# A change to a kernel

A Trainium2 kernel in Tile. Each change is traced through the code before it is run; then its result is given, and at the end why.

## The inputs

From the reference program:

~~~python
D_MODEL = 1024
BATCH = 1
SEQ = 512
DEPTH = 2
N_MIXERS = 2
N_A = (DEPTH + 1) // 2
N_B = DEPTH // 2
SSM_EXPAND = 2
D_INNER = SSM_EXPAND * D_MODEL
SSM_HEAD_DIM = 64
SSM_HEADS = D_INNER // SSM_HEAD_DIM
SSM_GROUPS = 8
SSM_HPG = SSM_HEADS // SSM_GROUPS
SSM_STATE = 128
CONV_K = 4
CONV_DIM = D_INNER + 2 * SSM_GROUPS * SSM_STATE
SSM_IN_DIM = D_INNER + CONV_DIM + SSM_HEADS
NORM_GROUP = D_INNER // SSM_GROUPS
CHUNK = 128
DT_MIN = 0.001
DT_MAX = 0.1
MLA_HEADS = 16
Q_LORA = 384
KV_LORA = 256
QK_NOPE = 64
QK_ROPE = 32
V_DIM = 64
QK_DIM = QK_NOPE + QK_ROPE
MLA_IN_DIM = Q_LORA + KV_LORA + QK_ROPE
ROPE_THETA = 10000.0
Q_BLOCK = 128
D_FF = 2816
EPS = 1e-6
DEPTH_2 = 1
HEAD_DIM = 64
BLOCK = 128
SWA_Q_HEADS = 8
SWA_KV_HEADS = 2
SWA_GROUP = SWA_Q_HEADS // SWA_KV_HEADS
WINDOW = 128
SWA_WIDTH = SWA_Q_HEADS * HEAD_DIM
KV_WIDTH = SWA_KV_HEADS * HEAD_DIM
LRU_WIDTH = D_MODEL // 4
LRU_BLOCKS = 8
LRU_BLOCK_W = LRU_WIDTH // LRU_BLOCKS
CONV_WIDTH = 4
LRU_C = 8.0
def setup_inputs(seed=0):
    out = dict(first_inputs(seed))
    for name, value in second_inputs(seed + 1).items():
        if name != "x":
            out[name + "_2"] = value
    return out
def setup_inputs(seed=0):
    import zlib
    import numpy as np
    out = dict(_drawn_inputs(seed))
    spreads = {}
    factors = {'mla_q_a_norm': 5.921,
     'mla_kv_a_norm': 3.462,
     'mla_q_norm': 5.507,
     'mla_k_norm': 5.454,
     'lru_ba_2': 64.0,
     'lru_bx_2': 50.66,
     'b_router_group_2': 18.292,
     'b_router_expert_2': 53.933,
     'norm_ffn_2': 2.84,
     'sinks_2': 3.836,
     'conv_b_2': 5.262}
    for name, (base, spread) in spreads.items():
        noise = np.random.default_rng([zlib.crc32(name.encode()), seed]).standard_normal(out[name].shape)
        drawn = base * np.exp(spread * noise) if base else spread * noise
        out[name] = jnp.asarray(drawn.astype(out[name].dtype))
    for name, factor in factors.items():
        out[name] = (out[name] * factor).astype(out[name].dtype)
    return out
~~~

## The kernel

This version passes the check below. Parts that the changes do not touch are left out, as marked.

~~~python
import numpy as np
from contextlib import ExitStack
import concourse.bass as bass
import concourse.tile as tile
from concourse import bacc, bass_utils, mybir
F32 = mybir.dt.float32
PE = mybir.EngineType.PE
F32R = mybir.dt.float32r
BF16 = mybir.dt.bfloat16
I32 = mybir.dt.int32
U32 = mybir.dt.uint32
AF = mybir.ActivationFunctionType
ALU = mybir.AluOpType
AX = mybir.AxisListType
PSUM = bass.MemoryType.PSUM
P = 128
S = 512
NT = S // P
D = 1024
DB = D // P
# ... lines 21 to 27 left out
def blk(i, n=P):
    return slice(i * n, (i + 1) * n)
# ... lines 30 to 34 left out
def col_unit(w):
    k = w.shape[0] // P
    return w.reshape(k, P, w.shape[1]).transpose(1, 0, 2).reshape(P, -1)
def row_units(w):
    return [col_unit(w[k:k + 2 * P, blk(dq, 512)]) for dq in range(2) for k in range(0, w.shape[0], 2 * P)]
def ffn_units(wg, wu, wd, parts=FF_HALVES):
    units = []
# ... lines 42 to 47 left out
def ssm_units(w_in, w_out):
    zdt = np.concatenate([w_in[:, :256], w_in[:, 6144:6176]], axis=1)
    units = [col_unit(zdt[blk(k, 512)]) for k in range(2)]
# ... lines 51 to 58 left out
class Stream:
# ... lines 60 to 88 left out
    def next(self, width, eng=None, pieces=1):
        raw = self.load(width)
        wh = self.pool.tile([P, max(width, 1024)], F32R, tag="wh", name="wh")
        wl = self.pool.tile([P, max(width, 1024)], F32R, tag="wl", name="wl")
        for i in range(pieces):
            c = blk(i, width // pieces)
            self.K.split(wh[:, c], wl[:, c], raw[:, c], eng)
        return wh, wl
class Kern:
# ... lines 98 to 102 left out
        self.ps = ep(name="ps", bufs=4, space=PSUM)
# ... lines 104 to 111 left out
    def pool(self, ctx, name, bufs=1, side=None):
        return ctx.enter_context(self.tc.tile_pool(name=name, bufs=bufs, reuse_waits="tile", side=side))
# ... lines 114 to 123 left out
        return self.ps.tile([P, S], F32, tag="ps", name=name)
# ... lines 125 to 145 left out
        for _ in range(3):
# ... lines 147 to 150 left out
    def rstd_cols(self, ssq, n, ps=None):
        nc, pool = self.nc, self.nrm
        ps = (ps or self.psum)("ps_ssq")
# ... lines 154 to 163 left out
        ps = (ps or self.psum)("ps_rb")
# ... lines 165 to 191 left out
    def ffn(self, x, wcols, st, bg=None):
        nc = self.nc
        with ExitStack() as ctx:
# ... lines 195 to 205 left out
            def hidden(pg, pu):
# ... lines 207 to 211 left out
                hh = act.tile([P, S], F32R, tag="ah", name="hh")
# ... lines 213 to 215 left out
            for f0, f1 in FF_HALVES:
                hs = []
# ... lines 218 to 231 left out
    def row_matmul(self, hs, st, evac, last=2):
        for _ in self.row_steps(len(hs), hs, st, evac, last):
            pass
    def row_steps(self, n, hs, st, evac, last=2):
# ... lines 236 to 256 left out
    def ssm(self, x, wcols, st, V, R):
        nc, C = self.nc, self.consts
        with ExitStack() as ctx:
            ctx.enter_context(self.tc.manual_schedule(engines={PE}))
            gtp = self.pool(ctx, "sgt", 16)
            gts, hs = [], []
            out = self.row_steps(16, hs, st, lambda d, p: nc.vector.tensor_add(x[d], x[d], p))
            def part(pool, b, hi, lo):
                hh = pool.tile([P, S], F32R, tag=hi, name="ghi")
# ... lines 266 to 284 left out
    def ssm_groups(self, ctx, gtp, gts, x, wcols, st, V, R):
        nc, C = self.nc, self.consts
        t1 = self.pool(ctx, "st1", 1)
        t2 = self.pool(ctx, "st2", 2)
# ... lines 289 to 298 left out
        def product(ps):
# ... lines 300 to 342 left out
        for _ in scan:
            yield
    def ssm_tables(self, t1, E, pz):
        nc, R, r = self.nc, E["R"], E["r"]
# ... lines 347 to 361 left out
    def ssm_decay(self, t1, E):
        nc, C, dta = self.nc, self.consts, E["dta"]
        W = NT * SH
        pa, pz, pt, pr = self.psum("pa"), self.psum("pz"), self.psum("pt"), self.psum("pr")
# ... lines 366 to 372 left out
        def perm(a):
# ... lines 374 to 381 left out
    def ssm_scan(self, g, t1, t2, gtp, gts, E):
        nc, C, V, R = self.nc, self.consts, E["V"], E["R"]
# ... lines 384 to 387 left out
        G = []
        for h in range(4):
# ... lines 390 to 392 left out
            nc.tensor.matmul(pR.rearrange("p (a b) -> p a b", b=P), C["identb"],
                             C["late"].unsqueeze(1).to_broadcast([P, NT, P]), start=False, stop=True)
            G.append(t1.tile([P, NT, P], F32, tag=f"G{h}", name=f"G{h}"))
# ... lines 396 to 487 left out
        T = lambda s: pool.tile([P, n], F32, tag=f"{tag}_{s}", name=f"{tag}_{s}")
        e, z, q, o = T("e"), T("z"), T("q"), T("o")
        nc.scalar.activation(e, v, AF.Abs)
        nc.scalar.activation(e, e, AF.Exp, scale=-1.0)
# ... lines 492 to 501 left out
MH, QD, HG = 16, 96, 4
def mla_units(w_in, w_q, w_kv, w_out):
    kv, cq = w_in[:, 384:], w_in[:, :384]
    units = [col_unit(cq[blk(k, 256)]) for k in range(4)]
# ... lines 506 to 511 left out
    nc, C = self.nc, self.consts
    with ExitStack() as ctx:
        per = self.pool(ctx, "mper", 1)
# ... lines 515 to 522 left out
        t2 = self.pool(ctx, "mt2", 2)
# ... lines 524 to 530 left out
    T = lambda n: pool.tile([P, NT, 16], F32, name=n)
# ... lines 532 to 549 left out
    T = lambda k: pool.tile([P, NT, n, 16], F32, tag=f"{tag}{k}", name=f"{tag}{k}")
# ... lines 551 to 569 left out
def mla_proj(self, t0, t1, t2, x, wcols, st, V, R, cs, qr, kn, v, ks):
    nc, C = self.nc, self.consts
# ... lines 572 to 576 left out
    parts = ((0, 384, (2, 2, 2, 2), ((0, 384),)), (384, 288, (3, 3, 2), ((384, 640), (640, 672))))
    rs = []
    cT = [None] * 5
    def latents(b0, b1):
        for b in range(b0, b1):
# ... lines 582 to 584 left out
            hh = self.xw.tile([P, S], F32R, tag=f"xh{b}", name=f"cth{b}")
# ... lines 586 to 615 left out
    def queries():
        for n in range(4):
# ... lines 618 to 637 left out
            nc.gpsimd.tensor_mul(qr[:, :, hd, :64], qr[:, :, hd, :64],
                                 hr[:, 0].unsqueeze(3).to_broadcast([P, NT, HG, 64]))
            yield
            self.rope(t1, qr[:, :, hd, 64:], qr[:, :, hd, 64:], qg, hr[:, 1], HG, "qro")
            yield
    queries = queries()
    for _ in range(4):
        next(queries)
    with self.tc.issue_after(last.ins if hasattr(last, "ins") else last):
        for _ in range(4):
            next(queries)
    for _ in range(4):
        next(queries)
    latents(3, 5)
    krp = t1.tile([P, NT, 32], F32, name="krp")
    self.rope(t1, krp.unsqueeze(2), prj[:, :, 640:].unsqueeze(2), kg, rs[1][:, 1].unsqueeze(2), 1, "kro")
# ... lines 654 to 656 left out
    for k in ks:
        nc.scalar.copy(k[64:], pk[:32])
    hs = t1.tile([P, 4, NT, HG], F32, name="hs")
    for n in range(4):
        pp = [self.pacc("ps_kv") for _ in range(NT)]
        w = st.next(1024)
# ... lines 663 to 667 left out
        for c in range(NT):
            pv = pp[c].rearrange("p (h d) -> p h d", d=P)
            nc.vector.tensor_copy(kn[:, c, hd], pv[:, :, :64])
            nc.scalar.copy(v[:, c, hd], pv[:, :, 64:])
        sk = t2.tile([P, NT, HG, 64], F32, tag="hsq", name="hsk")
        nc.scalar.square(sk, kn[:, :, hd])
        nc.vector.reduce_sum(hs[:, n], sk, axis=AX.X)
        nc.vector.tensor_scalar(hs[:, n], hs[:, n], 1.0 / 64, EPS, op0=ALU.mult, op1=ALU.add)
        kr = self.rsqrt(t2, hs[:, n].rearrange("p a b -> p (a b)"), NT * HG, "hk").rearrange("p (a b) -> p a b", a=NT)
        nc.gpsimd.tensor_mul(kn[:, :, hd], kn[:, :, hd], kr.unsqueeze(3).to_broadcast([P, NT, HG, 64]))
    return queries
def mla_attend(self, t2, t3, V, qr, kn, v, ks, gain, q, x, st):
    nc, C = self.nc, self.consts
    B, hs = {}, []
    def heads(h):
# ... lines 683 to 692 left out
        mx = t2.tile([P, NT], F32, tag="mx", name="mx")
        sm = t2.tile([P, NT], F32, tag="sm", name="sm")
        B[h] = dict(qT=qT, kT=kT, mx=mx, sm=sm)
    def scores(h, i):
        t, n = B[h], (i + 1) * P
        ps = self.pacc("ps_s")
        nc.tensor.matmul(ps[:, :n], t["qT"][:, blk(i)], t["kT"][:, :n], start=True, stop=False)
        nc.tensor.matmul(ps[:, blk(i)], C["identb"], C["causal"], start=False, stop=True)
        nc.vector.reduce_max(t["mx"][:, i:i + 1], ps[:, :n], axis=AX.X, negate=True)
        half = "a" if i < 2 else "b"
        pr = t3.tile([P, 256 if i < 2 else S], F32, tag="pr" + half, name="pr" + half)
        nc.scalar.activation(pr[:, :n], ps[:, :n], AF.Exp, bias=t["mx"][:, i:i + 1], accum_out=t["sm"][:, i:i + 1])
        t["pr", i] = pr
    def turn(h, i):
        t, n = B[h], (i + 1) * P
        pt = self.psum("ps_pT")
        for j in range(i + 1):
            nc.tensor.transpose(pt[:, blk(j)], t["pr", i][:, blk(j)], C["ident"])
        half = "a" if i < 2 else "b"
        pT = t3.tile([P, 256 if i < 2 else S], F32, tag="pT" + half, name="pT" + half)
        if i % 2:
            nc.scalar.copy(pT[:, :n], pt[:, :n])
        else:
            nc.vector.tensor_copy(pT[:, :n], pt[:, :n])
        t["pT", i] = pT
    def values(h, i):
        t = B[h]
        if i == 0:
            t["po"] = self.psum("ps_o")
        for j in range(i + 1):
            nc.tensor.matmul(t["po"][:, blk(i, 64)], t["pT", i][:, blk(j)], v[:, j, h], start=j == 0, stop=j == i)
# ... lines 724 to 726 left out
        nc.vector.reciprocal(ri, t["sm"])
# ... lines 728 to 730 left out
        nc.vector.tensor_mul(ob[:, :, h % 2], t["po"][:, :NT * 64].rearrange("p (a b) -> p a b", b=64),
                             ri.unsqueeze(2).to_broadcast([P, NT, 64]))
        del B[h]
    def turn_out(b):
# ... lines 735 to 737 left out
        hh = self.xw.tile([P, S], F32R, tag=f"xh{(b + 5) % 8}", name=f"oh{b}")
        hl = self.xw.tile([P, S], F32R, tag=f"xl{(b + 5) % 8}", name=f"ol{b}")
        self.split(hh, hl, p)
        hs.append((hh, hl))
    out = self.row_steps(8, hs, st, lambda d, p: nc.vector.tensor_add(x[d], x[d], p))
    N = MH * NT
    heads(0)
    for j in range(N + 6):
        h, i = divmod(j, NT)
        if j < N:
            scores(h, i)
        if i == 1 and h + 1 < MH:
            heads(h + 1)
        if 2 <= j < N + 2:
            turn(*divmod(j - 2, NT))
        if 3 <= j < N + 3:
            values(*divmod(j - 3, NT))
        if j % 8 == 5 and j > 8:
            turn_out(j // 8 - 1)
        next(q, None)
        if j >= N - 1 and j < N + 5:
            next(out)
    for _ in out:
        pass
for f in (mla, rope_tables, rope, rope_gains, mla_proj, mla_attend):
    setattr(Kern, f.__name__, f)
QPERM = (0, 4, 1, 5, 2, 6, 3, 7)
NE = 16
def hybrid_units(w_in, w_out):
    qa = np.concatenate([w_in[:, blk(h, 64)] for h in QPERM], axis=1)
    cols = lambda o: w_in[:, o:o + P]
    units = [col_unit(qa[:, blk(i)]) for i in range(4)] + [col_unit(cols(512))]
    tok = np.concatenate([w_in[:, 640:768], w_in[:, 1792:2052]], axis=1)
    units += [col_unit(tok[blk(i, 256)]) for i in range(4)]
    units += [col_unit(cols(o)) for o in (1280, 1408, 1536, 1664, 768, 1024, 896, 1152)]
    return units + [w_out[blk(k)] for k in range(DB)]
def moe_units(wg, wu, wd):
    units = []
    for e in range(NE + 1):
        if e < NE:
            w = np.concatenate([wg[e], wu[e]], axis=1)
            units += [col_unit(w[blk(k, 256)]) for k in range(4)]
        if e > 0:
            units += [wd[e - 1, blk(k)] for k in range(2)]
    return units
def modulation(self, V):
    nc, C = self.nc, self.consts
# ... lines 785 to 793 left out
    yield
    for j in range(6):
        acc = pool.tile([P, D], F32, tag="macc", name="macc", bufs=1)
        for k in range(DB):
            w = pool.tile([P, D], F32, tag="mraw", name="mraw", bufs=2)
# ... lines 799 to 803 left out
            yield
# ... lines 805 to 810 left out
        if j > 1:
            row = pool.tile([1, D], F32, tag="mrow", name="mrow", bufs=1)
# ... lines 813 to 817 left out
            if j == 4:
                gain = pool.tile([1, D], F32, tag="macc", name="mgain", bufs=1)
# ... lines 820 to 822 left out
        yield
def modulated(self, x, gain, shift, scale, T):
    nc, pool, C = self.nc, self.nrm, self.consts
    ssq = pool.tile([P, S], F32, tag="ssq", name="ssq")
    for d in range(DB):
        if d == 0:
            nc.scalar.square(ssq, x[d])
        else:
            sq = pool.tile([P, S], F32, tag="sq", name="sq", bufs=2)
            nc.scalar.square(sq, x[d])
            nc.vector.tensor_add(ssq, ssq, sq)
    g = T.hx.tile([P, DB], F32, tag="gmod", name="gmod")
    nc.vector.scalar_tensor_tensor(g, scale, 1.0, gain, op0=ALU.add, op1=ALU.mult)
    def turn(q, copy):
        for c in range(NT):
# ... lines 838 to 840 left out
            copy(T.x[:, c, blk(q, 512)], p)
    turn(0, nc.scalar.copy)
    r = self.rstd_cols(ssq, D, self.pacc)
    turn(1, nc.scalar.copy)
    dg = pool.tile([P, NT, P], F32, tag="sq", name="dg", bufs=2)
# ... lines 846 to 850 left out
    for d in range(DB):
        h = pool.tile([P, S], F32, tag="sq", name="hm", bufs=2)
        nc.vector.tensor_mul(h, x[d], rb)
        nc.scalar.activation(h, h, AF.Identity, scale=g[:, d:d + 1], bias=shift[:, d:d + 1])
# ... lines 855 to 857 left out
        out.append((hi, lo))
    return out
def hybrid(self, ctx_out, x, st, V, R, T):
    nc, C, m = self.nc, self.consts, self.mod
    with ExitStack() as ctx:
        ctx.enter_context(self.tc.manual_schedule(engines={PE}))
        self.route_start(T, V, R)
        T.hx = self.pool(ctx, "hx")
        T.x = T.hx.tile([P, NT, D], F32, name="xtok")
        first = [st.next(1024) for _ in range(3)]
        h = self.modulated(x, V["norm_mix"], m[:, 0:8], m[:, 8:16], T)
        with ExitStack() as c1:
            hs, w, rest = self.hybrid_mix(ctx, c1, first, h, st, V, R, T)
        self.hybrid_out(ctx, hs, w, rest, T)
def hybrid_mix(self, ctx, c1, first, h, st, V, R, T):
    nc, C = self.nc, self.consts
# ... lines 874 to 877 left out
    nc.scalar.dma_start(gate, self.modrow[0:1].to_broadcast([P, D]))
    qk = {}
    def product(ps):
        w = st.next(1024)
        p = ps("ps_in")
        for k in range(DB):
            self.mm3(p, (w[0][:, blk(k)], w[1][:, blk(k)]), h[k], k == 0, k == DB - 1)
            if k == 3:
                yield
        return p
    def whole(gen):
        while True:
            try:
                next(gen)
# ... lines 892 to 899 left out
    pp = [self.pacc("ps_q") for _ in first]
# ... lines 901 to 903 left out
    pp.append(whole(product(self.pacc)))
    qa = []
    for b, p in enumerate(pp):
        t = swp.tile([P, S], F32, name=f"qa{b}")
        nc.scalar.mul(t, p, 0.125)
        qa.append(t)
    ka = swp.tile([P, S], F32, name="ka")
    nc.scalar.copy(ka, whole(product(self.psum)))
    vt = fxp.tile([P, NT, 388], F32, name="vt")
    pv = [self.pacc("ps_v") for _ in range(NT)]
    for u in range(4):
        w = st.next(776)
        for k in range(2):
            for c in range(NT):
                self.mm3(pv[c][:, :388], (h[2 * u + k][0][:, blk(c)], h[2 * u + k][1][:, blk(c)]),
                         (w[0][:, blk(k, 388)], w[1][:, blk(k, 388)]), u + k == 0, u == 3 and k == 1)
    for c in range(NT):
        nc.scalar.copy(vt[:, c], pv[c][:, :388])
    ya = swp.tile([P, NT, 512], F32, name="ya")
    yc = T.hx.tile([P, NT, 256], F32, name="yc")
    hs = [None] * DB
    F = {}
    def parts(b):
        hs[b] = tuple(self.xw.tile([P, S], F32R, tag=f"x{n}{b}", name=f"y{n}{b}") for n in "hl")
# ... lines 928 to 941 stand in the diff
            nc.tensor.transpose(p[:, blk(c)], ya[:, c, blk(b)], C["ident"])
        self.split(*parts(b), p)
    ra = T.hx.tile([P, NT], F32, name="ass")
    rc = T.hx.tile([P, NT], F32, name="css")
    def done_a(i):
        nc.scalar.activation(att.tile([P, S], F32, tag="pr", name="asq"), ya[:, i], AF.Square, accum_out=ra[:, i:i + 1])
# ... lines 948 to 952 left out
    def done_c(i):
        s = rc[:, i:i + 1]
        nc.scalar.activation(att.tile([P, S], F32, tag="pr", name="csq")[:, :256], yc[:, i], AF.Square, accum_out=s)
# ... lines 956 to 958 left out
    def turn_c(i):
        p = self.psum("ps_yT")
        for b in range(2):
            nc.tensor.transpose(p[:, blk(b)], yc[:, i, blk(b)], C["ident"])
        for b in range(2):
            self.split(hs[6 + b][0][:, blk(i)], hs[6 + b][1][:, blk(i)], p[:, blk(b)])
    w = []
    def out_weights():
        swc.close()
        how = self.pool(ctx, "how", 3, side="right")
        for k in range(DB):
            raw = st.load(1024)
            if k < 6:
                pool = how if k > 2 else self.wp
                hi = pool.tile([P, 1024], F32R, tag="wh", name="oh")
                lo = pool.tile([P, 1024], F32R, tag="wl", name="ol")
                hl = [(hi[:, blk(q, 512)], lo[:, blk(q, 512)]) for q in range(2)]
            else:
                hl = [[self.xp.tile([P, 512], F32R, tag=f"x{4 * k - 24 + 2 * q + i}", name="ox") for i in range(2)]
                      for q in range(2)]
            nc.gpsimd.tensor_mul(raw, raw, gate)
            for q in range(2):
                self.scaled_split(*hl[q], raw[:, blk(q, 512)], V["out_gain"][:, k:k + 1])
            w.append(hl)
    units = self.swa_units(att, sml, qa, ka, vt, ab, R, ya, done_a)
    na = len(units)
# ... lines 985 to 995 stand in the diff
        if 2 <= j < n + 2:
# ... lines 997 to 1009 stand in the diff
    B = {}
    def unit(i, tt, j):
        n = P if i == 0 else 2 * P
        k0, nb = (i + 1) * P - n, n // P
        q0 = 4 * j + 2 * tt
        hh = slice(q0, q0 + 2)
        U = {}
        def scores():
            if q0 == 0:
                B[i] = {k: sml.tile([P, 8], F32, tag="a" + k, name="a" + k) for k in ("mx", "sm", "es")}
            b = B[i]
            ps = self.pacc("ps_s")
            rr = blk(j, 64)
            pv = ps[:, :2 * n].rearrange("p (a b) -> p a b", a=2)
            nc.tensor.matmul(pv, C["identb"], ab[:, hh, 256 - n:], start=True, stop=False)
            for t in range(2):
                nc.tensor.matmul(pv[:, t], qa[2 * tt + t][rr, blk(i)], ka[rr, k0:k0 + n], start=False, stop=t == 1)
            nc.vector.reduce_max(b["mx"][:, hh], pv, axis=AX.X)
            nc.vector.tensor_max(b["mx"][:, hh], b["mx"][:, hh], R["sinks"][:, hh])
            nc.vector.tensor_scalar(b["mx"][:, hh], b["mx"][:, hh], -1.0, None, op0=ALU.mult)
            U["pr"] = att.tile([P, S], F32, tag="pr", name="pr")
            for t in range(2):
                nc.scalar.activation(U["pr"][:, t * n:t * n + n], pv[:, t], AF.Exp, bias=b["mx"][:, q0 + t:q0 + t + 1],
                                     accum_out=b["sm"][:, q0 + t:q0 + t + 1])
        def turn():
            pt = self.psum("ps_pT")
            for a in range(2 * nb):
                nc.tensor.transpose(pt[:, blk(a)], U["pr"][:, blk(a)], C["ident"])
            U["pT"] = att.tile([P, S], F32, tag="pT", name="pT")
            (nc.scalar.copy if j else nc.vector.tensor_copy)(U["pT"][:, :2 * n], pt[:, :2 * n])
        def values():
            b = B[i]
            if q0 == 0:
                b["po"] = self.psum("ps_o")
            for t in range(2):
                for a in range(nb):
                    nc.tensor.matmul(b["po"][:, blk(q0 + t, 64)], U["pT"][:, blk(t * nb + a)],
                                     vt[:, i + 1 - nb + a, blk(j, 64)], start=a == 0, stop=a == nb - 1)
            if q0 < 6:
                return
            nc.vector.tensor_add(b["es"], b["mx"], R["sinks"])
            nc.scalar.activation(b["es"], b["es"], AF.Exp)
            nc.vector.tensor_add(b["sm"], b["sm"], b["es"])
            nc.vector.reciprocal(b["sm"], b["sm"])
            nc.vector.tensor_mul(y[:, i].rearrange("p (a b) -> p a b", b=64),
# ... lines 1055 to 1061 stand in the diff
    v = pool.tile([P, NT, 4], F32, name="foxv")
    nc.vector.tensor_add(v, vt[:, :, 384:], R["fox_bf"].unsqueeze(1).to_broadcast([P, NT, 4]))
    nc.vector.tensor_scalar(v, v, -1.0, None, op0=ALU.mult)
    sp = self.softplus(pool, v.rearrange("p a b -> p (a b)"), 4 * NT, "fx").rearrange("p (a b) -> p a b", b=4)
    F["R"] = rhs = pool.tile([P, S], F32R, name="foxr")
    base = pool.tile([P, S], F32, name="foxb")
# ... lines 1068 to 1072 left out
    F["L"] = [pool.tile([P, S], F32R, name=f"foxl{h}") for h in range(4)]
    def finish():
        pr = self.psum("ps_cumT")
        for c in range(NT):
            for k in range(c + 1):
                nc.tensor.matmul(pr[:4, blk(c)], sp[:, k], C["tri"] if k == c else C["ones"], start=k == 0, stop=k == c)
        nc.scalar.copy(rhs[:4], pr[:4])
        nc.vector.tensor_sub(rhs[32:36], pr[:4], rhs[:4].bitcast(F32))
        for a, b in ((64, 0), (96, 32)):
            nc.vector.tensor_scalar(base[a:a + 4], rhs[b:b + 4].bitcast(F32), -1.0, None, op0=ALU.mult)
        for h in range(4):
            nc.gpsimd.tensor_scalar(F["L"][h], base, C["sel"][:, h:h + 1].bitcast(F32), None, op0=ALU.mult)
    return finish
# ... lines 1086 to 1130 stand in the diff
    nc.scalar.dma_start(bd, self.aps["lru_w"])
    small = lambda n, w=2: pool.tile([P, w], F32, tag=n, name=n)
    hb, nl, s4 = small("lru_hb", 4), small("lru_nl"), small("lru_s4")
    nc.vector.tensor_scalar(hb, V["lru_b"], 0.5, None, op0=ALU.mult)
    nc.vector.tensor_scalar(nl, V["lru_lam"], -1.0, None, op0=ALU.mult)
    sp = self.softplus(pool, nl, 2, "lsp")
# ... lines 1137 to 1139 left out
    for b in range(2):
        xc = T(0)
        p = yield from product(self.pacc)
        w = lambda k: V["lru_conv_w"][:, 2 * k + b:2 * k + b + 1]
        nc.scalar.activation(xc, p, AF.Identity, scale=w(3), bias=V["lru_conv_b"][:, b:b + 1])
        for k in (2, 1, 0):
            s = 3 - k
            nc.vector.scalar_tensor_tensor(xc[:, s:], p[:, :S - s], w(k), xc[:, s:], op0=ALU.mult, op1=ALU.add)
        yield
# ... lines 1149 to 1159 stand in the diff
            pg = self.pacc("ps_gate")
            nc.tensor.matmul(pg, bd[:, 2 * q + b], xc, start=True, stop=True)
            t = T(1 + q)
            nc.scalar.activation(t, pg, AF.Tanh, scale=0.5, bias=hb[:, 2 * q + b:2 * q + b + 1])
            g.append(t)
        nc.vector.tensor_scalar(g[0], g[0], 1.0, s4[:, b:b + 1], op0=ALU.add, op1=ALU.mult)
        a = T(3)
        nc.scalar.activation(a, g[0], AF.Exp, scale=-1.0)
# ... lines 1168 to 1173 left out
        nc.vector.scalar_tensor_tensor(u, u, 0.5, g[1], op0=ALU.mult, op1=ALU.mult)
        if b == 0:
            nc.scalar.square(ssq, u)
        else:
            q = self.nrm.tile([P, S], F32, tag="sq", name="lsq", bufs=2)
            nc.scalar.square(q, u)
# ... lines 1180 to 1186 stand in the diff
    yield
    rb = self.to_rows(self.xp, r, "x0")
    for b in range(2):
        nc.vector.tensor_mul(out[b], out[b], rb)
        self.split(*parts(4 + b), out[b])
    yield
def hybrid_out(self, ctx, hs, w, rest, T):
    nc, C = self.nc, self.consts
# ... lines 1195 to 1197 left out
    t2 = self.pool(ctx, "ho2", 2)
    shift, gain = rows.tile([P, D], F32, name="shift_f"), rows.tile([P, D], F32, name="gain_f")
    nc.scalar.dma_start(shift, self.modrow[1:2].to_broadcast([P, D]))
    nc.scalar.dma_start(gain, self.modrow[2:3].to_broadcast([P, D]))
    ss, hx, xT, r = {}, {}, {}, {}
    def out(c, q):
        p = self.pacc("ps_out")
        for k in range(DB):
            self.mm3(p, (hs[k][0][:, blk(c)], hs[k][1][:, blk(c)]), w[k][q], k == 0, k == DB - 1)
            if k == 3:
                yield
        cols = blk(q, 512)
        xq = T.x[:, c, cols]
        nc.vector.tensor_add(xq, xq, p)
        if q == 0:
            ss[c] = t2.tile([P, 2], F32, tag="oss", name="oss")
            hx[c] = t2.tile([P, D], F32, tag="oh", name="oh")
        nc.scalar.activation(t1.tile([P, 512], F32, tag="osq", name="osq"), xq, AF.Square, accum_out=ss[c][:, q:q + 1])
        nc.gpsimd.tensor_mul(hx[c][:, cols], xq, gain[:, cols])
# ... lines 1217 to 1222 left out
    def turn(c, q):
# ... lines 1224 to 1227 left out
        T.turned = nc.scalar.copy(t, p).ins
    def route(c):
        h = hx.pop(c)
# ... lines 1231 to 1235 left out
        L = t2.tile([P, 20], F32, tag="oL", name="oL")
        nc.vector.scalar_tensor_tensor(L, p[:, :20], r[c], T.rc, op0=ALU.mult, op1=ALU.add)
        return self.route_chunk(t2, c, L, T)
    def go(gen):
        for _ in gen:
            pass
    for c in reversed(range(NT)):
        first = c == NT - 1
        o = out(c, 0)
        next(o)
        if not first:
            turn(c + 1, 1)
# ... lines 1248 to 1253 left out
        next(o)
        turn(c, 0)
        go(o)
    turn(0, 1)
    weights = route(0)
    self.route_ranks(T)
    T.found = self.route_token(T.pool, T, 0)
# ... lines 1261 to 1271 left out
def token_rstd(self, pool, x):
# ... lines 1273 to 1275 left out
    nc.scalar.activation(sq, x, AF.Square, accum_out=ss)
    nc.vector.tensor_scalar(ss, ss, 1.0 / D, EPS, op0=ALU.mult, op1=ALU.add)
    return self.rsqrt(pool, ss, 1, "tr")
def route_start(self, T, V, R):
    nc, C = self.nc, self.consts
    tile_ = T.pool.tile
    T.h = self.dram.tile([S, D], F32, name="expert_in")
    T.mask = tile_([P, NT, NE], BF16, name="emask")
    T.weight = tile_([P, NT, NE], F32, name="eweight")
    C["onesb"] = tile_([P, P], BF16, name="onesb")
    nc.gpsimd.memset(C["onesb"], 1.0)
    T.gate_f = tile_([P, D], F32, name="gate_f")
    nc.scalar.dma_start(T.gate_f, self.modrow[3:4].to_broadcast([P, D]))
    wr = tile_([P, DB, 20], F32, name="wr")
    nc.scalar.dma_start(wr, self.aps["w_router"])
    ps = self.psum("ps_rc")
    for k in range(DB):
        nc.tensor.matmul(ps[:, :20], self.mod[:, 16 + k:17 + k].to_broadcast([P, P]), wr[:, k],
                         start=k == 0, stop=k == DB - 1)
    T.rc = tile_([P, 20], F32, name="rc")
    nc.vector.tensor_add(T.rc, ps[:, :20], R["b_router"])
    gc = tile_([P, DB], F32, name="gain_c")
    nc.vector.scalar_tensor_tensor(gc, self.mod[:, 24:32], 1.0, V["norm_ffn"], op0=ALU.add, op1=ALU.mult)
    T.wg = tile_([P, DB, 20], F32, name="wg")
    nc.vector.tensor_mul(T.wg, wr, gc.unsqueeze(2).to_broadcast([P, DB, 20]))
    T.place = tile_([P, NT, NE, 2], BF16, name="eplace")
# ... lines 1302 to 1308 stand in the diff
def route_chunk(self, pool, c, L, T):
    nc, C = self.nc, self.consts
    t = lambda n, w=1: pool.tile([P, w], F32, tag="r" + n, name="r" + n)
    def top(src, tag, n):
        mx, oh, k = t(tag + "m"), t(tag + "o", n), t(tag + "k")
        nc.vector.reduce_max(mx, src, axis=AX.X)
        nc.vector.scalar_tensor_tensor(oh, src, mx, C["order"][:, 16 - n:], op0=ALU.is_ge, op1=ALU.mult)
        nc.vector.reduce_max(k, oh, axis=AX.X)
        nc.vector.tensor_scalar(oh, oh, k, None, op0=ALU.is_equal)
        return mx, oh
    gm, go = top(L[:, :4], "g", 4)
# ... lines 1320 to 1323 left out
    nc.vector.tensor_tensor(v(E), v(L[:, 4:]), off.unsqueeze(2).to_broadcast([P, 4, 4]), op=ALU.add)
# ... lines 1325 to 1328 left out
    def weights():
        nm, e, gp = t("nm"), t("ge", 4), t("gp")
        nc.vector.tensor_scalar(nm, gm, -1.0, None, op0=ALU.mult)
        nc.scalar.activation(e, L[:, :4], AF.Exp, bias=nm, accum_out=gp)
        p2, w1 = t("p2"), t("w1")
        nc.vector.tensor_sub(p2, m2, m1)
        nc.scalar.activation(p2, p2, AF.Exp)
# ... lines 1336 to 1343 left out
def route_ranks(self, T):
    nc, C = self.nc, self.consts
    tile_ = T.pool.tile
    ps = self.psum("ps_rank")
    for c in reversed(range(NT)):
        for k in reversed(range(c + 1)):
            nc.tensor.matmul(ps[:, blk(c, NE)], C["before"] if k == c else C["onesb"], T.mask[:, k],
                             start=k == c, stop=k == 0)
    for c in reversed(range(NT)):
        nc.tensor.matmul(ps[:, blk(NT, NE)], C["onesb"], T.mask[:, c], start=c == NT - 1, stop=c == 0)
    rank = tile_([P, NT, NE], F32, name="erank")
    pv = ps[:, :NT * NE].rearrange("p (a b) -> p a b", b=NE)
    nc.vector.scalar_tensor_tensor(rank, pv, 1.0, T.mask, op0=ALU.add, op1=ALU.mult)
    T.rank = rank
    T.count = ps
def route_most(self, T):
    nc = self.nc
    most = T.pool.tile([P, 1], F32, name="most")
    nc.vector.reduce_max(most, T.count[:, blk(NT, NE)], axis=AX.X)
    T.most = T.pool.tile([P, 1], I32, name="most_i")
    nc.vector.tensor_copy(T.most, most)
def route_table(self, T):
    nc = self.nc
    rest = T.pool.tile([P, NT, NE], F32, name="erest")
    nc.vector.tensor_copy(T.parts[:, :, :, 0], T.weight)
    nc.vector.tensor_sub(rest, T.weight, T.parts[:, :, :, 0])
    nc.vector.tensor_copy(T.parts[:, :, :, 1], rest)
    nc.vector.tensor_sub(rest, rest, T.parts[:, :, :, 1])
# ... lines 1372 to 1383 stand in the diff
    nc.vector.tensor_add(tok, tok, ps[:, 0:1])
# ... lines 1385 to 1394 stand in the diff
    res = self.pool(ctx, "eres", side="right")
    a = res.tile([P, NT, D], F32, name="x_out")
    nf = res.tile([P, D], F32, name="norm_final")
    nc.scalar.dma_start(nf, self.aps["gain_rows"][:, blk(1, D)].to_broadcast([P, D]))
    with ExitStack() as c0:
        wp = self.pool(c0, "ewp", 10)
        t2 = self.pool(c0, "et2", 2)
# ... lines 1402 to 1405 left out
        def fetch(e):
            rows[e] = t3.tile([P, D], F32, tag="hg", name="hg")
            off = bass.IndirectOffsetOnAxis(ap=T.src[:, e:e + 1], axis=0)
            return nc.gpsimd.indirect_dma_start(out=rows[e], out_offset=None, in_=T.h[:, :], in_offset=off).ins
        def turn(e):
            h = tuple(t2.tile([P, DB, P], F32R, tag=n, name=n) for n in ("eh", "el"))
            self.transpose_split(rows.pop(e), *h)
            return h
        def find(e):
            self.route_token(t2, T, e)
            fetch(e)
            self.route_weight(T, e)
        fetched = fetch(0)
# ... lines 1419 to 1430 stand in the diff
            if 0 < e < NE:
                pg = self.pacc("ps_gu")
                self.expert_in(st, h, pg, 0)
            if e > 0:
                sT = tuple(t2.tile([P, 2, P], F32R, tag=n, name=n) for n in ("eah", "eal"))
# ... lines 1436 to 1441 left out
            if e + 1 < NE:
                h = turn(e + 1)
            if e + 3 < NE:
                find(e + 3)
            if e > 0:
                y = self.expert_down(t3, st, sT, T)
            if e >= NE - 1:
                last.append(y)
            elif e > 0:
                nc.gpsimd.indirect_dma_start(out=self.expert_out[:, :], in_=y, in_offset=None, compute_op=ALU.add,
                                             out_offset=bass.IndirectOffsetOnAxis(ap=T.dst[:, e - 1:e], axis=0))
# ... lines 1453 to 1460 left out
def expert_add(self, t2, t3, ys, T, a):
    nc, C = self.nc, self.consts
    pT = t3.tile([P, D], F32R, tag="hg", name="permT").rearrange("p (a b c) -> p a b c", a=2, b=NT)
    for i, tok in enumerate(T.tok[-2:]):
        nc.vector.tensor_scalar(tok, tok, 1.0, None, op0=ALU.add)
        for c in range(NT):
            nc.vector.tensor_scalar(pT[:, i, c], C["iota"], float(P * c), tok, op0=ALU.add, op1=ALU.is_equal)
    hl = [[t2.tile([P, DB, P], F32R, tag=n, name=n).rearrange("p a b -> p (a b)") for n in ("eh", "el")] for _ in ys]
# ... lines 1469 to 1471 left out
    for c, q in ((0, 0), (1, 0), (0, 1), (1, 1), (2, 0), (2, 1), (3, 0), (3, 1)):
        p = self.psum("ps_y")
        for i in range(4):
            nc.tensor.matmul(p, pT[:, i // 2, c], hl[i // 2][i % 2][:, blk(q, 512)], start=i == 0, stop=i == 3)
        aq = a[:, c, blk(q, 512)]
        nc.vector.tensor_add(aq, aq, p)
def final(self, pool, a, nf, out):
    nc = self.nc
    o = []
    for i in range(0, NT, 2):
        ss = pool.tile([P, 2], F32, tag="fs", name="fs")
        for c in range(2):
            o.append(pool.tile([P, D], F32, tag=("ey", "hg")[c], name="fo"))
            nc.scalar.activation(o[-1], a[:, i + c], AF.Square, accum_out=ss[:, c:c + 1])
# ... lines 1486 to 1495 left out
def expert_in(self, st, h, pg, u0):
    for u in range(u0, u0 + 2):
        w = st.next(1024, self.nc.gpsimd if u % 2 else None)
# ... lines 1499 to 1501 left out
def expert_down(self, t3, st, a, T):
    nc = self.nc
    pd = [self.pacc("ps_d") for _ in range(2)]
    ws = [st.next(1024) for _ in range(2)]
# ... lines 1506 to 1511 left out
def expert_rest(self, widths, T, a):
    nc, C = self.nc, self.consts
    with ExitStack() as ctx:
        t1 = self.pool(ctx, "xt1", 1)
        t2 = self.pool(ctx, "xt2", 2)
        wp = self.pool(ctx, "xwp", 3)
        rest = t1.tile([P, NT, NE], F32, name="rest")
        nc.vector.scalar_tensor_tensor(rest, T.rank, float(P), T.weight, op0=ALU.is_gt, op1=ALU.mult)
        pt = self.psum("ps_rT")
        for c in range(NT):
            nc.tensor.transpose(pt[:NE, blk(c)], rest[:, c], C["ident"])
# ... lines 1523 to 1525 left out
        nc.scalar.copy(cT, cz)
        nc.scalar.copy(cT[:NE], pt[:NE])
        nc.vector.tensor_sub(cT[32:32 + NE], pt[:NE], cT[:NE].bitcast(F32))
        hh = t1.tile([P, NT, DB, P], F32R, name="xhh")
        hl = t1.tile([P, NT, DB, P], F32R, name="xhl")
        for c in range(NT):
            h = t2.tile([P, D], F32, tag="xh", name="xh")
            nc.sync.dma_start(h, T.h[blk(c)])
            self.transpose_split(h, hh[:, c], hl[:, c])
# ... lines 1535 to 1537 left out
        def inner(e):
            pr = self.psum("ps_R")
            nc.tensor.matmul(pr, C["sel"][:64, e:e + 1].to_broadcast([64, P]), cT, start=True, stop=True)
            cr = t2.tile([P, S], F32, tag="xcr", name="xcr")
            nc.scalar.copy(cr, pr)
            pg = [self.pacc("ps_xg") for _ in range(4)]
            for u in range(4):
                w = st.next(1024)
                for q in range(2):
                    k = 2 * u + q
                    for f in range(4):
                        s = slice(q * 512 + f * P, q * 512 + (f + 1) * P)
                        self.mm3(pg[f].rearrange("p (a b) -> p a b", b=P), (w[0][:, s], w[1][:, s]),
                                 (hh[:, :, k], hl[:, :, k]), k == 0, k == DB - 1)
# ... lines 1552 to 1588 left out
def shape_consts():
    i = np.arange(P)
    f = np.float32
    sq = {
# ... lines 1593 to 1597 left out
        "iota": np.tile(i[None, :] + 1, (P, 1)).astype(f),
# ... lines 1599 to 1644 left out
    row = {
        "dt_bias": i["ssm_dt_bias"][0], "a_log": i["ssm_a_log"][0], "d_skip": i["ssm_d"][0],
        "q_norm": i["mla_q_norm"][0], "k_norm": i["mla_k_norm"][0], "sinks": i["sinks_2"][0],
        "fox_bf": i["fox_bf_2"][0],
        "b_router": np.concatenate([i["b_router_group_2"][0], i["b_router_expert_2"][0]]),
        "inv_freq": inv, "order": np.arange(16, 0, -1).astype(f),
# ... lines 1651 to 1676 left out
    t = K.cst.tile([P, nv], F32, name="cols")
    K.nc.sync.dma_start(t, K.aps["cols"])
    return named(t, COLS)
def load_consts(K, V):
    nc = K.nc
    C = K.consts
# ... lines 1683 to 1685 left out
        C[name] = sq[:, blk(n)]
# ... lines 1687 to 1697 left out
    R = named(rt, ROWS)
# ... lines 1699 to 1704 left out
def body(tc, aps, out, widths, stages=ALL):
    with ExitStack() as ctx:
        K = Kern(ctx, tc, aps)
        nc = K.nc
        T = Tokens()
        with ExitStack() as c0:
# ... lines 1711 to 1714 left out
            V = load_cols(K)
# ... lines 1716 to 1719 left out
            R = load_consts(K, V)
# ... lines 1721 to 1757 left out
~~~

## The check

Each version is built for the chip and then run in the instruction-level simulator with its race detector on. The run must end, and the outputs must be finite and agree with the reference within bounds. A version can fail by a data race, a semaphore race, a deadlock, NaN or inf, wrong values, a read of memory that it has not written, or a refusal by the build. The simulator fills memory that was never written with NaN and refuses most reads of bytes that still belong to an earlier tile. Tile gives a tile its slot at its first write; tiles of one tag take their slots in the order in which the code first writes them, while other ready work may be reordered; a deadlock over slots is found when the kernel is built. The race detector takes semaphore waits and drains, with what follows from them, as order. Queue order serves between TensorE's matmuls and transposes, except in the row-tile case below; on another engine it does not order a compute instruction's write after an earlier compute instruction's read, whatever the distance. It also counts as data races, when nothing orders them, two engines on one PSUM bank and 32-partition quadrant, reads included; two matmuls from different row tiles of one tiling mode into one bank and quadrant; and two Pool instructions in which different Q7 cores both read or both write the same 16 partitions, the cores being counted from each operand's start partition. A wait on an engine's compute instruction covers its earlier compute instructions. Most reads of SBUF or PSUM bytes last written under another tensor's name are refused, padding included.

## Change 1, to the kernel above

~~~diff
--- before.py
+++ after.py
@@ -928,14 +928,15 @@
         return hs[b]
     def projections():
         gates = self.fox_prepare(fxp, vt, R, F)
-        for i in range(4):
+        yield from self.lru(product, V, parts, T.hx, lambda: keys(gates))
+    def keys(gates):
+        for n, i in enumerate((0, 2, 1, 3)):
             t = F[i] = fxp.tile([P, S], F32, name=f"qkc{i}")
             p = yield from product(self.pacc)
             nc.scalar.activation(t, p, AF.Copy, scale=0.125 if i < 2 else 1.0)
-            if i == 1:
+            if n == 0:
                 gates()
             yield
-        yield from self.lru(product, V, parts, T.hx)
     def turn_a(b):
         p = self.psum("ps_yT")
         for c in range(NT):
@@ -985,11 +986,17 @@
     units += self.fox_units(att, sml, F, vt, yc, done_c)
     n = len(units)
     fill = projections()
-    at = {na + 4: lambda: (parts(6), parts(7))}
+    ends = [j for j, u in enumerate(units) if j >= na and (j == len(units) - 1 or units[j + 1][3] != u[3])]
+    at = {}
+    def add(j, f):
+        at.setdefault(j, []).append(f)
+    add(na + 2, lambda: (parts(6), parts(7)))
     for b in range(4):
-        at[na + 6 + b] = lambda b=b: turn_a(b)
-    for i in range(NT - 1):
-        at[na + 10 + 4 * i] = lambda i=i: turn_c(NT - 1 - i)
+        add(na + 5 + b, lambda b=b: turn_a(b))
+    for i, j in enumerate(ends[:-1]):
+        add(max(j + 6, na + 9), lambda i=i: turn_c(NT - 1 - i))
+    add(na + 8, lambda: [0 for _ in fill])
+    add(na + 8, out_weights)
     for j in range(n + 3):
         if j < n:
             units[j][0]()
@@ -997,13 +1004,13 @@
             units[j - 2][1]()
         if 3 <= j:
             units[j - 3][2]()
-        next(fill, None)
-        if j in at:
-            at[j]()
-        if j == na + 11:
-            for _ in fill:
-                pass
-            out_weights()
+        for _ in range(1 + (j in (2, 5))):
+            next(fill, None)
+        for f in at.pop(j, ()):
+            f()
+    for j in sorted(at):
+        for f in at[j]:
+            f()
     return hs, w, lambda: turn_c(0)
 def swa_units(self, att, sml, qa, ka, vt, ab, R, y, done):
     nc, C = self.nc, self.consts
@@ -1055,7 +1062,7 @@
                                  b["po"].rearrange("p (a b) -> p a b", b=64),
                                  b["sm"].unsqueeze(2).to_broadcast([P, 8, 64]))
             done(i)
-        return scores, turn, values
+        return scores, turn, values, i
     return [unit(i, tt, j) for i in range(NT) for tt in range(2) for j in range(2)]
 def fox_prepare(self, pool, vt, R, F):
     nc, C = self.nc, self.consts
@@ -1086,45 +1093,51 @@
 def fox_units(self, att, sml, F, vt, y, done):
     nc, C = self.nc, self.consts
     B = {}
-    def unit(i, h):
-        n = (i + 1) * P
-        rr = slice(64 * (h % 2), 64 * (h % 2) + 64)
+    def unit(i, hs):
+        n, m = (i + 1) * P, len(hs)
+        h0, hh = hs[0], slice(hs[0], hs[-1] + 1)
         U = {}
         def scores():
-            if h == 0:
+            if h0 == 0:
                 B[i] = {k: sml.tile([P, 4], F32, tag="c" + k, name="c" + k) for k in ("mx", "sm")}
             b = B[i]
             ps = self.pacc("ps_s")
-            nc.tensor.matmul(ps[:, :n], F[h // 2][rr, blk(i)], F[2 + h // 2][rr, :n], start=True, stop=False)
-            nc.tensor.matmul(ps[:, :n], F["L"][h][:, blk(i)], F["R"][:, :n], start=False, stop=False)
-            nc.tensor.matmul(ps[:, blk(i)], C["identb"], C["causal"], start=False, stop=True)
-            nc.vector.reduce_max(b["mx"][:, h:h + 1], ps[:, :n], axis=AX.X, negate=True)
+            pv = ps[:, :m * n].rearrange("p (a b) -> p a b", a=m)
+            for a, h in enumerate(hs):
+                rr = blk(h % 2, 64)
+                nc.tensor.matmul(pv[:, a], F["L"][h][:, blk(i)], F["R"][:, :n], start=True, stop=False)
+                nc.tensor.matmul(pv[:, a], F[h // 2][rr, blk(i)], F[2 + h // 2][rr, :n], start=False, stop=False)
+                nc.tensor.matmul(pv[:, a, blk(i)], C["identb"], C["causal"], start=False, stop=True)
+            nc.vector.reduce_max(b["mx"][:, hh], pv, axis=AX.X, negate=True)
             U["pr"] = att.tile([P, S], F32, tag="pr", name="pr")
-            nc.scalar.activation(U["pr"][:, :n], ps[:, :n], AF.Exp, bias=b["mx"][:, h:h + 1],
-                                 accum_out=b["sm"][:, h:h + 1])
+            for a, h in enumerate(hs):
+                nc.scalar.activation(U["pr"][:, a * n:a * n + n], pv[:, a], AF.Exp, bias=b["mx"][:, h:h + 1],
+                                     accum_out=b["sm"][:, h:h + 1])
         def turn():
             pt = self.psum("ps_pT")
-            for j in range(i + 1):
+            for j in range(m * (i + 1)):
                 nc.tensor.transpose(pt[:, blk(j)], U["pr"][:, blk(j)], C["ident"])
             U["pT"] = att.tile([P, S], F32, tag="pT", name="pT")
-            (nc.scalar.copy if h % 2 else nc.vector.tensor_copy)(U["pT"][:, :n], pt[:, :n])
+            (nc.scalar.copy if h0 % 2 else nc.vector.tensor_copy)(U["pT"][:, :m * n], pt[:, :m * n])
         def values():
             b = B[i]
-            if h == 0:
+            if h0 == 0:
                 b["po"] = self.psum("ps_o")
-            for j in range(i + 1):
-                nc.tensor.matmul(b["po"][:, blk(h, 64)], U["pT"][:, blk(j)], vt[:, j, P + 64 * h:P + 64 * h + 64],
-                                 start=j == 0, stop=j == i)
-            if h < 3:
+            for a, h in enumerate(hs):
+                for j in range(i + 1):
+                    nc.tensor.matmul(b["po"][:, blk(h, 64)], U["pT"][:, blk(a * (i + 1) + j)],
+                                     vt[:, j, P + 64 * h:P + 64 * h + 64], start=j == 0, stop=j == i)
+            if hs[-1] < 3:
                 return
             nc.vector.reciprocal(b["sm"], b["sm"])
             nc.vector.tensor_mul(y[:, i].rearrange("p (a b) -> p a b", b=64),
                                  b["po"][:, :256].rearrange("p (a b) -> p a b", b=64),
                                  b["sm"].unsqueeze(2).to_broadcast([P, 4, 64]))
             done(i)
-        return scores, turn, values
-    return [unit(i, h) for i in reversed(range(NT)) for h in range(4)]
-def lru(self, product, V, parts, pool):
+        return scores, turn, values, i
+    heads = (((0, 1, 2, 3),), ((0, 1), (2, 3)), ((0,), (1,), (2,), (3,)), ((0,), (1,), (2,), (3,)))
+    return [unit(i, hs) for i in reversed(range(NT)) for hs in heads[i]]
+def lru(self, product, V, parts, pool, between):
     nc, C = self.nc, self.consts
     T = lambda i: self.xp.tile([P, S], F32, tag=f"x{i}", name=f"l{i}")
     bd = T(7).rearrange("p (a b) -> p a b", a=4)
@@ -1149,11 +1162,12 @@
         p = yield from product(self.pacc)
         gb, u = T(6), T(4 + b)
         nc.scalar.copy(gb, p)
-        nc.scalar.square(u, gb)
-        nc.vector.tensor_scalar(u, u, 0.044715, 1.0, op0=ALU.mult, op1=ALU.add)
-        nc.vector.tensor_mul(u, u, gb)
+        nc.gpsimd.tensor_mul(u, gb, gb)
+        nc.gpsimd.tensor_scalar(u, u, 0.044715, 1.0, op0=ALU.mult, op1=ALU.add)
+        nc.gpsimd.tensor_mul(u, u, gb)
         nc.scalar.activation(u, u, AF.Tanh, scale=float(np.sqrt(2.0 / np.pi)))
-        nc.vector.scalar_tensor_tensor(u, u, 1.0, gb, op0=ALU.add, op1=ALU.mult)
+        nc.gpsimd.tensor_scalar(u, u, 1.0, None, op0=ALU.add)
+        nc.gpsimd.tensor_mul(u, u, gb)
         yield
         g = []
         for q in range(2):
@@ -1180,7 +1194,8 @@
             nc.vector.tensor_add(ssq, ssq, q)
         out.append(u)
         yield
-    for _ in range(4):
+    yield from between()
+    for _ in range(2):
         yield
     r = self.rstd_cols(ssq, 256)
     yield
@@ -1302,7 +1317,7 @@
     for i in range(2):
         nc.gpsimd.tensor_copy(T.place[:, :, :, i], C["place"][:, blk(i, NT)].unsqueeze(2).to_broadcast([P, NT, NE]))
     T.parts = tile_([P, NT, NE, 3], BF16, name="eparts")
-    T.tok = []
+    T.tok, T.perm = [], {}
     T.src = tile_([P, NE], U32, name="esrc")
     T.dst = tile_([P, NE], U32, name="edst")
     T.w = tile_([P, NE], F32, name="ew")
@@ -1372,12 +1387,12 @@
     nc.vector.tensor_copy(T.parts[:, :, :, 2], rest)
 def route_token(self, pool, T, e):
     nc, C = self.nc, self.consts
-    T.perm = pool.tile([P, NT, P], BF16, tag="perm", name="perm", bufs=3 if e else 1)
-    nc.vector.tensor_tensor(T.perm, C["iota"].unsqueeze(1).to_broadcast([P, NT, P]),
+    perm = T.perm[e] = pool.tile([P, NT, P], BF16, tag="perm", name="perm", bufs=3 if e else 1)
+    nc.vector.tensor_tensor(perm, C["iota"].unsqueeze(1).to_broadcast([P, NT, P]),
                             T.rank[:, :, e:e + 1].to_broadcast([P, NT, P]), op=ALU.is_equal)
     ps = self.psum("ps_place")
     for c in range(NT):
-        nc.tensor.matmul(ps[:, :2], T.perm[:, c], T.place[:, c, e], start=c == 0, stop=c == NT - 1)
+        nc.tensor.matmul(ps[:, :2], perm[:, c], T.place[:, c, e], start=c == 0, stop=c == NT - 1)
     tok = pool.tile([P, 1], F32, tag="ptok", name="ptok")
     T.tok.append(tok)
     nc.vector.tensor_scalar(tok, ps[:, 1:2], 128.0, 8192.0, op0=ALU.mult, op1=ALU.add)
@@ -1385,10 +1400,10 @@
     nc.vector.tensor_scalar(T.src[:, e:e + 1], tok, float(S - 1), None, op0=ALU.min)
     return nc.vector.tensor_scalar(T.dst[:, e:e + 1], tok, C["spare"], None, op0=ALU.min).ins
 def route_weight(self, T, e):
-    nc = self.nc
+    nc, perm = self.nc, T.perm.pop(e)
     ps = self.psum("ps_weight")
     for c in range(NT):
-        nc.tensor.matmul(ps[:, :3], T.perm[:, c], T.parts[:, c, e], start=c == 0, stop=c == NT - 1)
+        nc.tensor.matmul(ps[:, :3], perm[:, c], T.parts[:, c, e], start=c == 0, stop=c == NT - 1)
     nc.vector.reduce_sum(T.w[:, e:e + 1], ps[:, :3], axis=AX.X)
 def moe(self, ctx, widths, V, R, T, out):
     nc, C = self.nc, self.consts
@@ -1419,12 +1434,14 @@
         with ExitStack() as c1:
             for i in (T.found, T.turned, fetched):
                 c1.enter_context(self.tc.issue_after(i))
-            self.route_weight(T, 0)
-            find(1)
-            find(2)
+            for e in (1, 2):
+                self.route_token(t2, T, e)
+                fetch(e)
             h = turn(0)
             pg = self.pacc("ps_gu")
             self.expert_in(st, h, pg, 0)
+            for e in range(3):
+                self.route_weight(T, e)
         most = nc.values_load(T.most[0:1, 0:1], min_val=0, max_val=S)
         s, last = None, []
         for e in range(NE + 1):
~~~

### Trace

1. The hunks in order.
- `projections`: `lru` now runs first and receives `keys(gates)` as `between`; `keys` visits i = 0, 2, 1, 3. Touches `F[i]`, `st.next(1024)` units and pacc banks.
- `hybrid_mix` schedule: `at` becomes lists; `parts`, `turn_a`, `turn_c`, the drain of `fill` and `out_weights` move; two extra `next(fill)`.
- `swa_units`: returns `i` as a fourth item.
- `fox_units`: several heads share one pacc bank, one `pr`, one `pT`.
- `lru`: GELU steps move to Pool; `yield from between()`; two idle yields instead of four.
- `route_start`, `route_token`, `route_weight`: `T.perm` becomes a dict by expert.
- `moe`: the tokens of 1 and 2 come first, the weights of 0..2 later.

2. Pace of `fill`. Does F exist when the fox scores start? Visible yields in `lru` per b: product 1, after the convolution 1, product 1, after GELU 1, end 1, so 5, and 10 for both. `keys` adds 2 per i, 8 in all, so F[3] is done at yield 18. There are 16 SWA units, so na = 16. Trips j = 0..15 make 16 calls, and j = 2 and j = 5 one more each: 18. At j = 16 the first fox unit (i = 3, h = 0) reads F[0], F[2], L[0], R. All have been written, `gates()` having run at n == 0. Hidden yields, if any, in the left-out `lru` lines could shift this a little; F[1] and F[3] are wanted only at j = 18.

3. Which weights do these products read? `product` does `w = st.next(1024)`, and the stream hands over units in the order of `hybrid_units`. That function is printed in full and no hunk touches it: after the four token units it lists `for o in (1280, 1408, 1536, 1664, 768, 1024, 896, 1152)`.

In the passing order, `for i in range(4)` took 1280, 1408, 1536, 1664 as F[0], F[1], F[2], F[3]: the query blocks (scale 0.125 for i < 2), then the key blocks. `lru` then took 768 (b = 0 convolution input), 1024 (b = 0 gate), 896 (b = 1 input) and 1152 (b = 1 gate). This fits a column layout of 256 LRU input columns at 768, 256 gate columns at 1024, 256 queries at 1280, 256 keys at 1536, and values with gates at 1792.

4. The changed order by hand. `lru` is entered first.
- b = 0, first product: unit 1280, query columns, goes through the convolution as LRU input.
- b = 0, second product: unit 1408, query columns, becomes `gb`.
- b = 1: units 1536 and 1664, key columns, as input and gate.
- `keys` n = 0, i = 0: unit 768, LRU input columns, becomes F[0].
- n = 1, i = 2: unit 1024, LRU gate columns, becomes F[2].
- n = 2, i = 1: unit 896; n = 3, i = 3: unit 1152.

Could anything between reorder them? `col_unit` packs each block alike, every unit is [128, 1024], and `next(1024)` names only a width. The loader lines in `Stream` are left out, but its call carries no column offset, and the passing order consumed the same list by position. All eight roles get another projection's weights, with no shape clash to stop the build. The order that the new consumption needs is 768, 1024, 896, 1152, 1280, 1536, 1408, 1664, and nothing printed produces it. This is a certain value fault in both the fox and the LRU branches.

5. Does it stay finite? Weights of the same input matrix give finite products. `Tanh` is bounded, the softmax subtracts its maximum through `bias=b["mx"]`, and the norms carry EPS. No NaN source is seen.

6. Fox bank sharing. For i = 0, m = 4 and n = 128, so `pv` fills 512 fp32, one bank. Each head issues L/R with start=True, the K=64 matmul, then the causal one. Does head 1's start spoil head 0? The Trainium skill's PSUM page says that a first matmul clears bits of the whole bank but not data; head 0's group is finished by then, so its sums stay.

Heads 0 and 1 use row halves 0..63 and 64..127 into one bank. Between these K=64 matmuls stand the causal matmul and the next L/R matmul, both over all 128 rows. Those share array rows with each half, so queue order runs through them: half 0, full, full, half 64. The two halves are never adjacent in one bank, so this closes on the printed order, with some reserve about the detector's treatment of the chain.

7. Fox indices. For i = 1, `pr` holds 2·256 = 512 columns and `pT` four blocks; `values` reads block `a * (i + 1) + j`, matching the transposes over `range(m * (i + 1))`. For i = 0, a runs 0..3 with j = 0. `b["po"]` is made at h0 == 0, and the final part runs when hs[-1] is 3. Correct.

8. Schedule ends. The unit count is 16 + 4 + 4 + 2 + 1 = 27, `ends` = 19, 23, 25, 26. `turn_c(3)` runs at 25, `turn_c(2)` at 29, `turn_c(1)` at 31, in the trailing loop. Their values ran at trips 22, 26 and 28. At j = 24 the list is `turn_a(3)`, drain, `out_weights`, so `ya` is read before `swc.close()`. `parts(6)` at j = 18 follows the last product, at j = 15, so `h` is no longer read.

9. Pool ops in `lru`: `u` and `gb` are both SBUF tiles from `self.xp`, and `gb` is copied from PSUM by ScalarE first. Pool never touches PSUM here. The form (1 + tanh)·gb is kept by the two instructions.

10. `T.perm`. `route_start` creates the dict before `route_token(T.pool, T, 0)`. Tiles for 1 and 2 take two of three "perm" buffers, and `route_weight` 0..2 pops each before `find(3)` writes another. No slot cycle shows.

11. Weighing. The reordering of `projections` against the unchanged `hybrid_units` is certain on every schedule, and it swaps the LRU and fox projections throughout. The row-half sharing is the only possible race, and full-row matmuls separate it. The forecast is a run that ends with finite outputs far from the reference.

Verdict before the run: it gives wrong values (chance of passing: 3 in 100).

### Result

The version failed with a data race.

~~~text
PsumBankConflict: PSUM bank conflict (core 0): PE WRITE(ps_s_17917) and the earlier PE WRITE(ps_s_17917) both use PSUM bank 5, partitions 0-31, and nothing orders them: the earlier instruction is PE instruction #10843 and engine PE is only synchronized with PE instructions through #10823. PSUM collision: two Tensor Engine matmuls from different row tiles (stationary operands at SBUF partitions 0 and 64, tiling mode 64x128) write the same PSUM bank quadrant (partitions 0-127 and 0-127) without ordering. The PE array runs different row tiles of one tiling mode concurrently; on trn2 this is NRT error 1004 (PSUM_COLLISION) at 4 or more fp32 columns per matmul and silently wrong sums at 1-2 columns.
Prior Instruction I-17919 :  PE Matmult out=[dt.float32@ps_s_17917_set:[[512, 128], [1, 256]]] in=[dt.float32@qkc2_17440_set:[[512, 64], [1, 256]], dt.float32@qkc0_17341_set+128:[[512, 64], [1, 128]]] start_tensor_calc=False stop_tensor_calc=False tile_size=(64, 128) tile_position=(0, 0) 
Current Instruction I-17922 :  PE Matmult out=[dt.float32@ps_s_17917_set+256:[[512, 128], [1, 256]]] in=[dt.float32@qkc2_17440_set+32768:[[512, 64], [1, 256]], dt.float32@qkc0_17341_set+32896:[[512, 64], [1, 128]]] start_tensor_calc=False stop_tensor_calc=False tile_size=(64, 128) tile_position=(64, 0) 
~~~

## Trying a fix

Both writes belong to one `ps_s` of the unit i=1, hs=(0, 1): I-17919 is head 0 on rows 0-63, columns 0-255; I-17922 is head 1 on rows 64-127 (`qkc2` +32768 = 64*512), columns 256-511. PE is synchronised only through #10823, the earlier write is #10843. Step 6 let the full-row matmuls between them order the halves; queue order does not serve across row tiles. `for a, h in enumerate(hs)` with `rr = blk(h % 2, 64)` brings it about, and the four heads of i=0 repeat it. Let the heads of one score bank share parity: (0, 2) and (1, 3), as SWA keeps one `j` per score bank. `mx` serves only as bias, so its columns may follow unit order. Step 4's weight order is a second fault; `hybrid_units` has to follow the new consumption.

~~~diff
--- before.py
+++ after.py
@@ -770,5 +770,5 @@
     tok = np.concatenate([w_in[:, 640:768], w_in[:, 1792:2052]], axis=1)
     units += [col_unit(tok[blk(i, 256)]) for i in range(4)]
-    units += [col_unit(cols(o)) for o in (1280, 1408, 1536, 1664, 768, 1024, 896, 1152)]
+    units += [col_unit(cols(o)) for o in (768, 1024, 896, 1152, 1280, 1536, 1408, 1664)]
     return units + [w_out[blk(k)] for k in range(DB)]
 def moe_units(wg, wu, wd):
@@ -1096,5 +1096,5 @@
     def unit(i, hs):
         n, m = (i + 1) * P, len(hs)
-        h0, hh = hs[0], slice(hs[0], hs[-1] + 1)
+        h0, m0 = hs[0], hs[0] * m
         U = {}
         def scores():
@@ -1109,8 +1109,8 @@
                 nc.tensor.matmul(pv[:, a], F[h // 2][rr, blk(i)], F[2 + h // 2][rr, :n], start=False, stop=False)
                 nc.tensor.matmul(pv[:, a, blk(i)], C["identb"], C["causal"], start=False, stop=True)
-            nc.vector.reduce_max(b["mx"][:, hh], pv, axis=AX.X, negate=True)
+            nc.vector.reduce_max(b["mx"][:, m0:m0 + m], pv, axis=AX.X, negate=True)
             U["pr"] = att.tile([P, S], F32, tag="pr", name="pr")
             for a, h in enumerate(hs):
-                nc.scalar.activation(U["pr"][:, a * n:a * n + n], pv[:, a], AF.Exp, bias=b["mx"][:, h:h + 1],
+                nc.scalar.activation(U["pr"][:, a * n:a * n + n], pv[:, a], AF.Exp, bias=b["mx"][:, m0 + a:m0 + a + 1],
                                      accum_out=b["sm"][:, h:h + 1])
         def turn():
@@ -1136,5 +1136,5 @@
             done(i)
         return scores, turn, values, i
-    heads = (((0, 1, 2, 3),), ((0, 1), (2, 3)), ((0,), (1,), (2,), (3,)), ((0,), (1,), (2,), (3,)))
+    heads = (((0, 2), (1, 3)), ((0, 2), (1, 3)), ((0,), (1,), (2,), (3,)), ((0,), (1,), (2,), (3,)))
     return [unit(i, hs) for i in reversed(range(NT)) for hs in heads[i]]
 def lru(self, product, V, parts, pool, between):
~~~

Each score bank now sees one row half. For pairs `m0` is 0 or 2, for single heads it is h, so the bias columns are distinct; `sm`, `po` and `y` stay in head order. The unit count becomes 28 and `ends` 19, 23, 25, 27, which leaves the turns at 25, 29 and 31. The units follow the products in order. What remains is risk from later parts that the race hid, such as the expert reordering and left-out lines. Chance of passing: 85 in 100.

The patched version passed the check.

The pass confirms that pairs of equal `h % 2` remove the row-tile conflict and that outputs agree under the new unit order; the patched version was not run on a chip. It cures the fault by never putting both row halves into one `ps_s` tile. It gives up the packing of four heads into one unit at i = 0, which becomes two. Neither the head pairing nor the `hybrid_units` edit was tested alone.

## Why change 1 failed

The rule that decides the case comes from the check: queue order serves between TensorE instructions except across row tiles, so two row tiles of one tiling mode on one bank and quadrant are ordered only by a wait or drain, or by what follows from one. The Trainium skill's PSUM page likewise leaves that synchronization to software. Before the change each head had its own `ps_s` tile, so one bank never met both halves between waits.

The second rule is positional: `st.next` hands over units in list order, so moving a product means moving its unit.

By the code, full-row matmuls stand between the two halves. Whether they keep the halves apart on a chip is not settled here, so harm there is unclear.

The trace in hindsight. Step 6 went wrong. It listed the exact pair and then closed it: "Those share array rows with each half, so queue order runs through them". That chain was assumed. The check's text excepts row tiles from queue order and takes semaphore waits and drains as order; none stands between the halves in `pv[:, 0]` and `pv[:, 1]`. The pair was visible in `rr = blk(h % 2, 64)` before the run.

Step 11 carried this on with "full-row matmuls separate it" and ranked the wrong values first. Here the detector stopped the run before any output comparison.

The unit order of steps 3 and 4 is a second fault by the code: the patched version lists (768, 1024, 896, 1152, 1280, 1536, 1408, 1664), the order step 4 derived, and its values agree. The old order was not run with the race removed. The counts in steps 2 and 8 hold for the failing version by the printed lines.

To carry over. When matmuls over fewer than 128 rows write one PSUM bank and quadrant, compare the start partitions of their operands: different row tiles of one tiling mode need an order that rests on a wait or drain under this check, and full-row matmuls issued between do not supply it.
